# A change to a kernel

A Trainium2 kernel in raw Bass. Each change is traced through the code before it is run; then its result is given, and at the end why.

## The inputs

From the reference program:

~~~python
D_MODEL = 1024
BATCH = 1
SEQ = 256
DEPTH = 1
ATTN_HEAD_DIM = 64
ATTN_HEADS = D_MODEL // ATTN_HEAD_DIM
ATTN_KV_HEADS = ATTN_HEADS // 4
ATTN_GROUP = ATTN_HEADS // ATTN_KV_HEADS
WINDOW = 128
MLSTM_HEADS = 8
MLSTM_V_DIM = D_MODEL // MLSTM_HEADS
MLSTM_QK_DIM = MLSTM_V_DIM // 2
MLSTM_CHUNK = 64
CONV_WIDTH = 4
GATE_SOFTCAP = 15.0
D_FF = ((8 * D_MODEL // 3 + 127) // 128) * 128
FFN_RESIDUAL_WEIGHT = 0.5
NORM_EPS = 1e-6
SZ_AQ = ATTN_HEADS * ATTN_HEAD_DIM
SZ_AK = ATTN_KV_HEADS * ATTN_HEAD_DIM
SZ_AV = ATTN_KV_HEADS * ATTN_HEAD_DIM
SZ_MQ = MLSTM_HEADS * MLSTM_QK_DIM
SZ_MK = MLSTM_HEADS * MLSTM_QK_DIM
SZ_MV = MLSTM_HEADS * MLSTM_V_DIM
SZ_MO = MLSTM_HEADS * MLSTM_V_DIM
SZ_MI = MLSTM_HEADS
SZ_MF = MLSTM_HEADS
SZ_GATES = 2 * D_MODEL
F_OFFSET = SPLIT_POINTS[7]
IN_WIDTH = SPLIT_POINTS[8] + SZ_GATES
MEM_TOKENS = 256
EPS = 1e-6
GLA_HEADS = 4
GLA_DK = 64
GLA_DV = 128
GLA_GATE_RANK = 16
GLA_GATE_NORM = 16.0
GLA_CHUNK = 64
MLA_HEADS = 8
MLA_V = 64
def setup_inputs(seed=0):
    out = dict(first_inputs(seed))
    for name, value in second_inputs(seed + 1).items():
        if name != "x":
            out[name + "_2"] = value
    return out
def setup_inputs(seed=0):
    import zlib
    import numpy as np
    out = dict(_drawn_inputs(seed))
    spreads = {}
    factors = {'attn_sinks': 7.427,
     'mlstm_head_norm': 2.941,
     'norm_mix_2': 3.087,
     'gla_gate_b_2': 2.87,
     'gla_out_norm_2': 7.546,
     'mla_q_a_norm_2': 8.0,
     'mla_kv_a_norm_2': 8.0,
     'mla_q_norm_2': 8.0,
     'mla_k_norm_2': 8.0,
     'norm_xa_2': 8.0,
     'norm_mem_2': 8.0,
     'xa_q_norm_2': 8.0,
     'xa_k_norm_2': 8.0,
     'norm_ffn_2': 13.47,
     'ffn_conv_b_2': 18.749}
    for name, (base, spread) in spreads.items():
        noise = np.random.default_rng([zlib.crc32(name.encode()), seed]).standard_normal(out[name].shape)
        drawn = base * np.exp(spread * noise) if base else spread * noise
        out[name] = __import__('jax').numpy.asarray(drawn.astype(out[name].dtype))
    for name, factor in factors.items():
        out[name] = (out[name] * factor).astype(out[name].dtype)
    return out
~~~

## The kernel

This version passes the check below. Parts that the changes do not touch are left out, as marked.

~~~python
import numpy as np
import concourse.bass as bass
from concourse import mybir
from contextlib import ExitStack
P = 128
T = 256
TB = T // P
D = 1024
DC = D // P
FF = 2816
FC = FF // P
FP = FC // 2
SLAB = 11 * 256
VEC_LOADS, SMALL_LOADS = 27, 12
EPS = 1e-6
NEG = -1.0e30
C_ID, C_ONE = 0, 128
C_PREV, C_OWN, C_ZERO, C_OWN2 = 256, 384, 512, 768
C_RESET, C_GLA, C_HOT = 896, 1152, 1280
C_INV, C_EPS = 1344, 1360
C_ALL = 1361
V_FFN1, V_MIX, V_FFN2, V_FINAL, V_MIX2, V_XA, V_MEM, V_FFN3 = 0, 8, 16, 24, 32, 40, 48, 56
V_BQ, V_BK, V_BMQK, V_BMO, V_BG = 64, 72, 74, 82, 90
V_HEAD, V_GATEB, V_GLA, V_QA, V_KVA, V_XQ, V_XK, V_MLAQ, V_MLAK = 106, 114, 116, 117, 119, 120, 121, 122, 123
# ... lines 25 to 28 left out
I_AQ, I_AK, I_AV, I_MQK, I_MV, I_MO, I_MI, I_G = 0, 1024, 1280, 1536, 2560, 3584, 4608, 4624
# ... lines 30 to 48 left out
    for kind, signals, each, stages in kinds:
        for sig, n in zip(signals, each):
# ... lines 51 to 68 left out
        for sig, n in order:
# ... lines 70 to 73 left out
MIX = 20
# ... lines 75 to 90 left out
def build(nc, A, consts, out):
    f32, f32r, i32 = mybir.dt.float32, mybir.dt.float32r, mybir.dt.int32
    ALU, ACT = mybir.AluOpType, mybir.ActivationFunctionType
    MUL, ADD, SUB, MAX, MIN = ALU.mult, ALU.add, ALU.subtract, ALU.max, ALU.min
    SLAB0, ACC0, SLABS = first_numbers()
    ctx = ExitStack()
    with ctx:
        def sb(name, shape, dt=f32, scope=ctx):
            return scope.enter_context(nc.sbuf_tensor(name, shape, dt))
        sems = {}
        def S(name):
            name = SHARED.get(name, (name, 0))[0]
            if name not in sems:
                sems[name] = ctx.enter_context(nc.semaphore("s_" + name))
            return sems[name]
        def signal(name, count):
            return S(name), SHARED.get(name, (name, 0))[1] + count
# ... lines 108 to 110 left out
        xT = sb("xT", [P, DC, T])
        xn = sb("xn", [P, DC, T])
        sq = sb("sq", [P, 4, 512])
        cst = sb("cst", [P, C_ALL])
        vec = sb("vec", [P, 256])
        std = sb("std", [P, 512])
        rstd = sb("rstd", [P, 512])
        bav = sb("bav", [P, 256])
        with ExitStack() as sc:
            bmv = sb("bmv", [P, 1024], scope=sc)
        with ExitStack() as sc:
# ... lines 122 to 133 stand in the diff
        stmp = sb("stmp", [P, 2, 512])
        vv = sb("vv", [P, 4])
        root = sb("root", [P, 4])
        rcol = sb("rcol", [P, 4])
# ... lines 138 to 166 left out
        alf = sb("alf", [P, TB, 8])
# ... lines 168 to 173 stand in the diff
        rxk = sb("rxk", [P, 2, 4])
# ... lines 175 to 180 left out
        ah = sb("ah", [P, DC, T], f32r)
        al = sb("al", [P, DC, T], f32r)
        with ExitStack() as sc:
            xraw = sb("xraw", [P, TB, D], scope=sc)
        with ExitStack() as sc:
            sigo = sb("sigo", [P, 8, T], scope=sc)
# ... lines 187 to 218 stand in the diff
            hh = sb("hh", [P, FC, T], f32r, scope=sc)
# ... lines 220 to 258 left out
        L = [ctx.enter_context(nc.psum_tensor(f"acc{i}", [P, 512], f32)) for i in range(2)]
        Q = [ctx.enter_context(nc.psum_tensor(f"part{i}", [P, 512], f32)) for i in range(6)]
# ... lines 261 to 270 stand in the diff
            return t[:, 2 * j:2 * j + 2, :].rearrange("p c t -> p (c t)")
        def rpair(t, j):
            return t[:, :, :].rearrange("p c t -> p (c t)")[:, bass.ds(j * 512, 512)]
        def f(ap):
            return ap.bitcast(f32)
# ... lines 276 to 285 stand in the diff
            return ap.rearrange("p (h a) -> p h a", a=1).broadcast_to([P, ap.shape[1], n])
        factor = rstd[:, 0:T].rearrange("p (a t) -> p a t", a=1).broadcast_to([P, 2, T])
# ... lines 288 to 291 left out
        def slab_used(eng, s, i=0, half=1):
            eng.wait_ge(*signal("w_used", 2 * s + half + 1 + 4 * i))
        def acc_freed(eng, n, i=0):
            eng.wait_ge(*signal(f"acc_free{n % 2}", n // 2 + 1 + i))
# ... lines 296 to 326 left out
        def split_hi(act, s, i=0, only=None):
            if s >= SLABS:
                return
            loaded(act, s, i)
            slot = s % 2
            if s in EXTRA:
                slab_used(act, s - 2)
                todo = parts(EXTRA[s], wh, slot)
                for n, (d, r) in enumerate(todo):
                    ins = nc.scalar.activation(d, r, ACT.Copy)
                ins.then_inc(S("w_hi"), 2)
                return
            nk, nw = shape_of(s)
            for half, (a, b) in enumerate(halves(nk)):
                if only is not None and half != only:
                    continue
                if s >= 2:
                    slab_used(act, s - 2, i, half if shape_of(s - 2) == (nk, nw) and s - 2 not in EXTRA else 1)
                nc.scalar.activation(wh[:, slot, a * nw:b * nw], raw[:, slot, a * nw:b * nw],
                                     ACT.Copy).then_inc(S("w_hi"), 1)
        def split_lo(dve, s, i=0, only=None):
            if s >= SLABS:
                return
            slot = s % 2
            if s in EXTRA:
                dve.wait_ge(*signal("w_hi", 2 * s + 2))
                for (d, r), (h, _) in zip(parts(EXTRA[s], wl, slot), parts(EXTRA[s], wh, slot)):
                    ins = nc.vector.tensor_tensor(d, r, f(h), SUB)
                ins.then_inc(S("w_lo"), 2)
                return
            nk, nw = shape_of(s)
            for half, (a, b) in enumerate(halves(nk)):
                if only is not None and half != only:
                    continue
                dve.wait_ge(*signal("w_hi", 2 * s + half + 1 + 4 * i))
                nc.vector.tensor_tensor(wl[:, slot, a * nw:b * nw], raw[:, slot, a * nw:b * nw],
                                        f(wh[:, slot, a * nw:b * nw]), SUB).then_inc(S("w_lo"), 1)
        block = ctx.enter_context(nc.Block())
        @block.sync
        def _(sp):
# ... lines 367 to 370 left out
            def load(s, i, src, kind=None):
                if s >= 2:
                    sp.wait_ge(*signal("w_lo", 2 * s - 2 + 4 * i))
                nk, nw = shape_of(s)
                if kind == "pe":
                    d = raw[:, s % 2, 0:8 * 160].rearrange("p (k c) -> p k c", k=8)
                elif kind == "uq":
                    d = raw[:, s % 2, 0:1536].rearrange("p (k c) -> p k c", k=2)
                elif kind == "ukv":
                    d = raw[:, s % 2, 0:1024]
                else:
                    d = raw[:, s % 2, 0:nk * nw].rearrange("p (k c) -> p k c", k=nk)
                sp.dma_start(d, src).then_inc(S(f"raw{s % 2}"), 16)
            def many(name, w, first):
                s0, count = SLAB0[name], dict((n, c) for n, c, _ in STAGES)[name]
                def body(i):
                    for r in range(2):
                        load(s0 + r, i, w[:, :, bass.ds(first + i * 512 + r * 256, 256)])
                if count > 2:
                    with sp.Fori(0, count // 2) as i:
                        body(i)
                else:
                    body(0)
# ... lines 394 to 417 left out
            def feed_forward(up, down, gate_w, up_w, down_w):
# ... lines 419 to 421 left out
                if s0 == 0:
                    load(0, 0, g[:, :, 0:256])
                    load(1, 0, u[:, :, 0:256])
                    sp.dma_start(cst[:, 256:C_ALL], consts[:, 256:C_ALL]).then_inc(S("consts"), 16)
                    gains_and_biases()
                with sp.Fori(1 if s0 == 0 else 0, FP) as i:
                    for r, w in ((0, g), (1, u)):
                        sp.wait_ge(*signal("w_lo", 2 * (s0 + r) - 2 + 4 * i))
                        d = raw[:, (s0 + r) % 2, 0:2048].rearrange("p (k c) -> p k c", k=8)
                        sp.dma_start(d, w[:, :, bass.ds(i * 256, 256)]).then_inc(S(f"raw{(s0 + r) % 2}"), 16)
                d = down_w.rearrange("(k p) c -> p k c", p=P)
                s0 = SLAB0[down]
                with sp.Fori(0, 4) as i:
                    for r in range(2):
                        load(s0 + r, i, d[:, 11 * r:11 * r + 11, bass.ds(i * 256, 256)])
            feed_forward("f1u", "f1d", A["ffn1_w_gate"][0], A["ffn1_w_up"][0], A["ffn1_w_down"][0])
# ... lines 438 to 450 stand in the diff
            load(s0, 0, win2[:, :, J_CKV:J_CKV + 160], "pe")
            load(s0 + 1, 0, win2[:, :, J_CQ:J_CQ + 256])
# ... lines 453 to 469 left out
        def _(pe):
            mm = nc.tensor.matmul
            def normed_input(st):
                return lambda k: k % 2 == 0 and pe.wait_ge(*signal(st + "_lo", k // 2 + 1))
# ... lines 474 to 559 left out
            def attention(st, units, scores, prob, probT, values, outputs):
# ... lines 561 to 578 left out
                def do_outputs(u):
# ... lines 580 to 582 left out
                    bank = Q[4 + u % 2]
                    for lo, hi, o0, hs in outputs:
                        for b in range(units[u]):
# ... lines 586 to 588 left out
                            ins = mm(bank[lo:hi, o0:o0 + P * len(hs)], v, x, start=b == 0 and o0 == 0,
# ... lines 590 to 612 stand in the diff
            pe.wait_ge(*signal("x_in", 16))
            def transpose_in(src, st, banks=Q[0:4]):
# ... lines 615 to 637 left out
            product(s, 0, 8, n, ah, al)
            open_acc(n + 1)
# ... lines 640 to 657 stand in the diff
                return (aq[p0:p0 + 64, hd // 2, blk * P:(blk + 1) * P],
                        akd[p0:p0 + 64, g, 0:(blk + 1) * P])
            at_scores, at_transposes, at_outputs = attention(
# ... lines 661 to 675 stand in the diff
            for m in range(MIX):
                u, odd = divmod(m, 2)
# ... lines 678 to 734 stand in the diff
            def memory_in(q, r):
# ... lines 736 to 739 left out
            def key_sums():
                pe.wait_ge(*signal("la_sq", 1))
                for b in range(TB):
                    mm(Q[1][:, b:b + 1], sq[:, 2, b * P:(b + 1) * P], ones[:, 0:1], start=b == 0, stop=True,
                       skip_group_check=True)
# ... lines 745 to 1021 left out
        def _(act):
# ... lines 1023 to 1126 left out
            win = A["w_in"][0].rearrange("(k p) c -> p k c", p=P)
# ... lines 1128 to 1150 left out
            feed_forward("f1u", "f1d", "n1", then=sines,
                         part=lambda j: norm_part("n2", V_MIX, from_accs("f1d"), j))
            stage_loop("wq", 4, None, st="n2")
            stage_loop("wkv", 2, None)
            def sigmoid(m):
                name, v, dst, k = ("wmo", V_BMO, sigo, m - 8) if m < 12 else ("wg", V_BG, gate, m - 12)
                acc_freed(act, ACC0[name] + k)
                for half in range(2):
# ... lines 1159 to 1164 stand in the diff
                u, odd = divmod(m, 2)
                split_hi(act, s_mix + m + 1)
# ... lines 1167 to 1169 left out
                    sigmoid(m - 1)
# ... lines 1171 to 1218 stand in the diff
                act.wait_ge(*signal("mg", k + 1))
                A_(pairs(ch, k), mgs[:, :], ACT.Copy).then_inc(S("mg_hi"), 1)
# ... lines 1221 to 1440 left out
            for j in range(2):
                act.wait_ge(*signal("xo_T", 2))
                A_(pairs(mh, j), Q[2 + j][:, :], ACT.Copy).then_inc(S("xo_hi"), 1)
            updating("xo", lambda j: norm_part("n8", V_FFN3, from_accs("xo"), j))
            feed_forward("f3u", "f3d", "n8", conv=True)
            for k in range(2):
                act.wait_ge(*signal("res_ps", 2 * k + 1))
                A_(res[:, k, 0:512], Q[2 * k][:, :], ACT.Copy).then_inc(S("resa"), 1)
        @block.vector
        def _(dve):
            V = nc.vector
            steps = [0]
            def link(ins, n=1):
# ... lines 1454 to 1463 stand in the diff
                    ins = V.scalar_tensor_tensor(xl[:, c, :], src[:, c, :], col(g + c), f(xh[:, c, :]), MUL, SUB)
# ... lines 1465 to 1482 left out
            def lows(st, src, xh, xl, n, j0=0):
                for j in range(n):
                    dve.wait_ge(*signal(st + "_hi", j + 1))
                    V.tensor_tensor(pairs(xl, j0 + j), pairs(src, j0 + j), f(pairs(xh, j0 + j)), SUB)\
                        .then_inc(S(st + "_lo"), 1)
# ... lines 1488 to 1558 left out
            def attention(st, units, prob, scale, mask, yout, sink=None):
# ... lines 1560 to 1583 left out
                def leave(u):
# ... lines 1585 to 1592 stand in the diff
                dve.wait_ge(*signal("x_ps", j + 1))
                V.tensor_copy(pairs(xT, j), Q[j][:, :]).then_inc(S("x_ok"), 1)
# ... lines 1595 to 1598 left out
            def narrow_inputs():
                dve.wait_ge(*signal("vec_ps", 1))
                V.tensor_copy(vec[:, 8:VEC0], Q[4][:, 8:VEC0])
                link(V.tensor_copy(vec[:, P:P + VEC1], Q[4][:, P:P + VEC1]))
# ... lines 1603 to 1610 stand in the diff
                V.tensor_scalar(nsink[:, 0:16], nsink[:, 0:16], -1.0, None, MUL)
# ... lines 1612 to 1676 left out
            conv_in = with_bias("wmqk", lambda k: pad[:, 2 * k:2 * k + 2, 3:T + 3], V_BMQK)
# ... lines 1678 to 1686 stand in the diff
                if m >= 10:
                    dve.wait_ge(*signal("sig", m - 9))
                scaled_out(name, k, two_t(stmp[:, k % 2, :]))
            def conv(c):
                part = std[:, (c % 2) * T:(c % 2 + 1) * T]
# ... lines 1692 to 1699 left out
            def m_gates():
                dve.wait_ge(*signal("m_e", 2))
                link(V.tensor_tensor_scan(Gc[:, :], cst[0:8, C_ONE:C_ONE + 1].broadcast_to([8, T]), lse[:, :], 0.0, MUL, ADD))
                V.scalar_tensor_tensor(ai[:, :], ti[:, 0:T], 15.0, Gc[:, :], MUL, ADD).then_inc(S("m_a"), 1)
                dve.wait_ge(*signal("m_a", 1))
                V.tensor_tensor_scan(Mx[:, :], cst[0:8, C_ONE:C_ONE + 1].broadcast_to([8, T]), ai[:, :], 0.0, MUL, MAX)\
# ... lines 1706 to 1718 stand in the diff
                if not odd and u < 8:
# ... lines 1720 to 1728 stand in the diff
                if not odd and 1 <= u <= 8:
                    leave(u - 1)
                if m == 0:
                    dve.wait_ge(*signal("pad0", 1))
# ... lines 1733 to 1737 left out
                    for_sigmoid(m)
# ... lines 1739 to 1799 stand in the diff
            for k in range(4):
# ... lines 1801 to 1803 left out
                V.tensor_tensor(mgb[:, :], L[n % 2][:, :], pairs(gate, 4 + k), MUL).then_inc(free_sem(n), 1)
                acc_freed(dve, n)
                V.tensor_tensor(mgs[:, :], mgb[:, :], pairs(gate, k), ADD).then_inc(S("mg"), 1)
                dve.wait_ge(*signal("mg_hi", k + 1))
                V.tensor_tensor(pairs(cl, k), mgs[:, :], f(pairs(ch, k)), SUB).then_inc(S("mg_lo"), 1)
# ... lines 1809 to 2122 left out
        def _(pool):
            G = nc.gpsimd
            def norm_pairs(st):
                for j in range(1, 4):
# ... lines 2127 to 2129 left out
                    G.tensor_tensor(sq[:, 0, :], sq[:, 0, :], sq[:, j, :], ADD).then_inc(S(st + "_ps"), 1)
                    if st == "n5":
                        if j > 1:
                            pool.wait_ge(*signal("n5_ps2", j - 1))
                        G.tensor_tensor(pairs(xn, 0), pairs(xn, 0), pairs(xn, j), ADD).then_inc(S("n5_ps2"), 1)
            def feed_forward(up):
                with pool.Fori(0, FP) as i:
                    pool.wait_ge(*signal(up + "_si", i + 1))
                    G.tensor_tensor(two_t(sil[:, :]), two_t(sil[:, :]), factor, MUL).then_inc(S(up + "_sr"), 1)
            norm_pairs("n1")
            feed_forward("f1u")
# ... lines 2141 to 2152 stand in the diff
            feed_forward("f2u")
            norm_pairs("n5")
            pool.wait_ge(*signal("n5_ss", 1))
            G.memset(att[:, :, :], 0.0).then_inc(S("att0"), 1)
# ... lines 2157 to 2160 left out
            G.memset(gpad[:, :, 0:2], 0.0).then_inc(S("gpad0"), 1)
            feed_forward("f3u")
def kernel(**inputs):
# ... lines 2164 to 2167 left out
    for name, a in inputs.items():
        a = np.ascontiguousarray(a)
        arrays[f"in_{name}"] = a
        A[name] = nc.dram_tensor(f"in_{name}", a.shape, mybir.dt.from_np(a.dtype), kind="ExternalInput").ap()
# ... lines 2172 to 2178 left out
~~~

## The check

Each version is built for the chip and then run in the instruction-level simulator with its race detector on. The run must end, and the outputs must be finite and agree with the reference within bounds. A version can fail by a data race, a semaphore race, a deadlock, NaN or inf, wrong values, a read of memory that it has not written, or a refusal by the build. The simulator fills memory that was never written with NaN and refuses most reads of bytes that still belong to an earlier tile.

## Change 1, to the kernel above

~~~diff
--- before.py
+++ after.py
@@ -122,12 +122,10 @@
             xkt = sb("xkt", [P, 2, 512], scope=sc)
         with ExitStack() as sc:
             stt_ = sb("stt_", [P, 3, 2, P], scope=sc)
-        keep = ctx.enter_context(ExitStack())
-        rh = sb("rh", [8, 512], f32r, scope=keep)
-        rl = sb("rl", [8, 512], f32r, scope=keep)
-        idr = sb("idr", [8, 8], f32r)
+        w1 = sb("w1", [P, 8, P])
         nsink = sb("nsink", [P, 32])
         wif = sb("wif", [P, DC, 16])
+        wifw = sb("wifw", [P, DC, 40])
         walr = sb("walr", [P, DC, 16])
         w2g = sb("w2g", [16, 256])
         bif = sb("bif", [8, 4])
@@ -168,6 +166,8 @@
         bet = sb("bet", [P, TB, 8])
         ssq = sb("ssq", [P, TB, 8])
         nF = sb("nF", [P, TB, 8])
+        dcol = sb("dcol", [P, TB, 8])
+        ssm = sb("ssm", [P, TB, 8])
         gss = sb("gss", [P, TB, 4])
         grs = sb("grs", [P, TB, 4])
         xss = sb("xss", [P, 2, 4])
@@ -187,32 +187,31 @@
             gate = sb("gate", [P, 16, T], scope=sc)
             with ExitStack() as s2:
                 aq = sb("aq", [P, 8, T], scope=s2)
-                mv = sb("mv", [P, TB, D], scope=s2)
-                akd = sb("akd", [P, 4, T], scope=s2)
-                av = sb("av", [P, TB, 256], scope=s2)
-                pad = sb("pad", [P, 8, T + 3], scope=s2)
-                gtok = sb("gtok", [P, TB, 16], scope=s2)
-                acol = sb("acol", [P, TB, 8], scope=s2)
-                ti = sb("ti", [8, 512], scope=s2)
-                lse = sb("lse", [8, T], scope=s2)
-                Gc = sb("Gc", [8, T], scope=s2)
-                ai = sb("ai", [8, T], scope=s2)
-                Mx = sb("Mx", [8, T], scope=s2)
-                gm = sb("gm", [8, T], scope=s2)
-                en = sb("en", [8, T], scope=s2)
-                rden = sb("rden", [8, T], scope=s2)
                 with ExitStack() as s3:
                     prob1 = sb("prob1", [P, 2, 4, T], scope=s3)
+                    mv = sb("mv", [P, TB, 8, P + 1], scope=s3)
                     probT1 = sb("probT1", [P, 2, 512], scope=s3)
-                with ExitStack() as s3:
-                    wm = sb("wm", [P, 8, 384], scope=s3)
+                    akd = sb("akd", [P, 4, T], scope=s3)
+                    av = sb("av", [P, TB, 256], scope=s3)
+                    pad = sb("pad", [P, 8, T + 3], scope=s3)
+                    cols = sb("cols", [P, 2, TB, 8], scope=s3)
+                    ecol = sb("ecol", [P, TB, 8], scope=s3)
+                    ti = sb("ti", [8, 512], scope=s3)
+                    lse = sb("lse", [8, T], scope=s3)
+                    Gc = sb("Gc", [8, T], scope=s3)
+                    ai = sb("ai", [8, T], scope=s3)
+                    Mx = sb("Mx", [8, T], scope=s3)
+                    gm = sb("gm", [8, T], scope=s3)
             with ExitStack() as s2:
+                el = sb("el", [P, DC, T], f32r, scope=s2)
+                eh = sb("eh", [P, DC, T], f32r, scope=s2)
                 bh = sb("bh", [P, DC, T], f32r, scope=s2)
                 bl = sb("bl", [P, DC, T], f32r, scope=s2)
+                mgb = sb("mgb", [P, 512], scope=s2)
+                mgs = sb("mgs", [P, 512], scope=s2)
+            with ExitStack() as s2:
                 ch = sb("ch", [P, DC, T], f32r, scope=s2)
                 cl = sb("cl", [P, DC, T], f32r, scope=s2)
-                mgb = sb("mgb", [P, 512], scope=s2)
-                mgs = sb("mgs", [P, 512], scope=s2)
         mo = sb("mo", [P, DC, T], f32r)
         mlo = sb("mlo", [P, DC, T], f32r)
         with ExitStack() as sc:
@@ -261,10 +260,6 @@
         ident = cst[:, C_ID:C_ID + P]
         ones = cst[:, C_ONE:C_ONE + P]
         eps = cst[:, C_EPS:C_EPS + 1]
-        def sel(h):
-            return idr[0:8, h:h + 1].broadcast_to([8, P])
-        def hot(h, rows=P):
-            return cst[0:rows, C_HOT + h * 8:C_HOT + (h + 1) * 8]
         def col(n, lo=0, hi=P):
             return vec[lo:hi, n:n + 1]
         def pairs(t, j):
@@ -276,10 +271,18 @@
         def two_t(ap):
             return ap.rearrange("p (c t) -> p c t", c=2)
         qk = pad[:, :, 3:T + 3]
+        w0 = xn
+        mtok = sq[:, :, :].rearrange("p a t -> p (a t)").rearrange("p (b f) -> p b f", b=TB)
+        rows = nc.dram_tensor("rows", (1, 8 * T), f32, kind="Internal").ap()
+        M_HEADS = ((0, 1, 2), (3, 4, 5), (6, 7))
+        M_BANKS = ((Q[2], Q[3]), (Q[4], Q[5]), (Q[0], Q[1]))
         alr = kr[0:16, :]
         ytok = xn[:, :, :].rearrange("p c t -> p (c t)").rearrange("p (b f) -> p b f", b=TB)
         qsq = xn[:, :, :].rearrange("p (j c) t -> p j (c t)", c=2)
         qd, ki, ke = gq, two_t(cum[:, :]), two_t(zg[:, :])
+        def numer(g, b):
+            n = len(M_HEADS[g])
+            return M_BANKS[g][b][:, 0:n * (P + 1)].rearrange("p (h e) -> p h e", h=n)
         def by_head(ap, n):
             return ap.rearrange("p (h e) -> p h e", h=n)
         def across(ap, n):
@@ -438,13 +441,19 @@
             many("wq", win, I_AQ)
             many("wkv", win, I_AK)
             many("wmqk", win, I_MQK)
-            many("wmv", win, I_MV)
+            for k in range(4):
+                if k == 3:
+                    sp.wait_ge(*signal("m_M", 1))
+                    sp.dma_start(rows[0].rearrange("(h t) -> h t", h=8), Mx[:, :]).then_inc(S("rows_out"), 16)
+                load(SLAB0["wmv"] + k, 0, win[:, :, I_MV + k * 256:I_MV + (k + 1) * 256])
+            sp.wait_ge(*signal("rows_out", 16))
+            sp.dma_start(w0[:, :, :].rearrange("p c t -> p (c t)"), rows.broadcast_to([P, 8 * T])).then_inc(S("rows_in"), 16)
             many("wmo", win, I_MO)
             many("wg", win, I_G)
             many("pa", A["w_proj_attn"][0].rearrange("(k p) c -> p k c", p=P), 0)
             many("pm", A["w_proj_mlstm"][0].rearrange("(k p) c -> p k c", p=P), 0)
             many("wo", A["w_out"][0].rearrange("(k p) c -> p k c", p=P), 0)
-            sp.wait_ge(*signal("m_num", 8))
+            sp.wait_ge(*signal("m_num", 3))
             sp.dma_start(memraw[:, :, :], A["mem_2"][0].rearrange("(b p) c -> p b c", p=P)).then_inc(S("mem_in"), 16)
             feed_forward("f2u", "f2d", A["ffn2_w_gate"][0], A["ffn2_w_up"][0], A["ffn2_w_down"][0])
             s0 = SLAB0["w2"]
@@ -590,23 +599,6 @@
                                      stop=b == units[u] - 1, skip_group_check=True)
                     ins.then_inc(S(st + "_pv"), 1)
                 return do_scores, do_transposes, do_outputs
-            def head_sums(st, x, heads, bank, o0, first, rows=P):
-                for j in range(heads // 2):
-                    pe.wait_ge(*signal(st + "_hs", j + 1))
-                    for c in range(2):
-                        h = 2 * j + c
-                        ins = mm(bank[0:8, o0:o0 + T], hot(h, rows), x[0:rows, j, c * T:(c + 1) * T],
-                                 start=first and h == 0, stop=h == heads - 1, skip_group_check=True)
-                ins.then_inc(S(st + "_ss"), 1)
-            def spread(st, o0, heads, banks, wait):
-                for j in range(heads // 2):
-                    wait(j)
-                    for c in range(2):
-                        h = 2 * j + c
-                        for x in (rh, rl):
-                            ins = mm(banks[j % len(banks)][:, c * T:(c + 1) * T], sel(h), x[0:8, o0:o0 + T],
-                                     start=c == 0 and x is rh, stop=c == 1 and x is rl, skip_group_check=True)
-                    ins.then_inc(S(st + "_sp"), 1)
             pe.wait_ge(*signal("ident", 16))
             pe.wait_ge(*signal("g1_in", 16))
             nc.tensor.transpose(Q[4][:, 0:8], g1raw[0:8, :], cst[0:8, C_ID:C_ID + 8]).then_inc(S("g1_ps"), 1)
@@ -640,18 +632,9 @@
             product(s + 1, 0, 8, n + 1, ah, al, tokens=True)
             def if_products():
                 pe.wait_ge(*signal("narrow", 1))
-                for b in range(TB):
-                    for k in range(DC):
-                        ins = mm(Q[5][:, b * 16:(b + 1) * 16], xT[:, k, b * P:(b + 1) * P], wif[:, k, :],
-                                 start=k == 0 and b == 0, stop=k == DC - 1, skip_group_check=True)
+                for k in range(DC):
+                    ins = mm(Q[5][0:40, 0:T], wifw[:, k, :], xT[:, k, :], start=k == 0, stop=k == DC - 1)
                 ins.then_inc(S("if_ps"), 1)
-            def if_transposes():
-                pe.wait_ge(*signal("if_tok", 1))
-                for g in range(2):
-                    for b in range(TB):
-                        ins = nc.tensor.transpose(Q[4][0:8, g * T + b * P:g * T + (b + 1) * P],
-                                                  gtok[:, b, g * 8:(g + 1) * 8], ident)
-                ins.then_inc(S("if_T"), 1)
             def a_scores(u, h):
                 g, blk = u // 2, u % 2
                 p0, hd = 64 * (h % 2), 4 * g + h
@@ -661,15 +644,50 @@
                 "at", [1, 2] * 4, a_scores, prob1, probT1,
                 lambda u, b, h: av[:, b, (u // 2) * 64:(u // 2 + 1) * 64],
                 [(0, 64, 0, [0, 2]), (64, P, 0, [1, 3])])
-            def m_spread():
-                pe.wait_ge(*signal("m_M", 1))
+            def m_columns():
+                pe.wait_ge(*signal("m_gm", 1))
+                for n, row in enumerate((ai, gm)):
+                    for b in range(TB):
+                        o = 256 + (n * TB + b) * 8
+                        ins = nc.tensor.transpose(Q[5][:, o:o + 8], row[0:8, b * P:(b + 1) * P], cst[0:8, C_ID:C_ID + 8])
+                ins.then_inc(S("m_col"), 1)
+            def m_scores(h):
+                p0 = 64 * (h % 2)
+                bank = Q[h % 6]
+                for b in range(TB):
+                    ks = qk[p0:p0 + 64, 4 + h // 2, b * P:(b + 1) * P]
+                    qs = qk[p0:p0 + 64, h // 2, b * P:T]
+                    ins = mm(bank[:, b * 256:b * 256 + T - b * P], ks, qs, start=b == 0, stop=True, skip_group_check=True)
+                ins.then_inc(S("m_qkT"), 1)
+            def m_scores_first():
+                pe.wait_ge(*signal("m_qk", 1))
+                pe.wait_ge(*signal("at_mx", 32))
+                pe.wait_ge(*signal("at_pt", 8))
                 pe.wait_ge(*signal("at_yo", 8))
-                for b in range(TB):
-                    ins = nc.tensor.transpose(Q[5][:, b * 8:(b + 1) * 8], ai[0:8, b * P:(b + 1) * P], cst[0:8, C_ID:C_ID + 8])
-                ins.then_inc(S("m_acol"), 1)
-                pe.wait_ge(*signal("at_pt", 8))
-                pe.wait_ge(*signal("m_Mr", 1))
-                spread("mm", 0, 8, Q[0:4], lambda j: None)
+                for h in range(6):
+                    m_scores(h)
+            def m_scores_last():
+                pe.wait_ge(*signal("m_S", 2))
+                for h in (6, 7):
+                    m_scores(h)
+            def m_numerators(g):
+                if g == 0:
+                    pe.wait_ge(*signal("pad0", 1))
+                pe.wait_ge(*signal("m_S", (4, 6, 8)[g]))
+                for n, h in enumerate(M_HEADS[g]):
+                    first, second = numer(g, 0)[:, n, :], numer(g, 1)[:, n, :]
+                    mm(first, w0[:, h, 0:P], mv[:, 0, h, :], start=n == 0, stop=True, skip_group_check=True)
+                    mm(second, w0[:, h, P:T], mv[:, 0, h, :], start=n == 0, stop=False, skip_group_check=True)
+                    ins = mm(second, w1[:, h, :], mv[:, 1, h, :], start=False, stop=True, skip_group_check=True)
+                ins.then_inc(S("m_num"), 1)
+            def mlstm_hooks(m):
+                u, odd = divmod(m, 2)
+                if odd and u < 8:
+                    return lambda k: k == 4 and at_transposes(u)
+                return {6: lambda k: k == 6 and m_columns(),
+                        17: lambda k: k == 4 and m_scores_first(),
+                        18: lambda k: (k == 3 and m_scores_last(), k == 6 and m_numerators(0)),
+                        19: lambda k: (k == 2 and m_numerators(1), k == 5 and m_numerators(2))}.get(m)
             s, n = SLAB0["wmqk"], ACC0["wmqk"]
             pe.wait_ge(*signal("keys", 1))
             acc_freed(pe, ACC0["wkv"] + 1)
@@ -678,57 +696,30 @@
                 if not odd and u < 8:
                     at_scores(u)
                 if not odd and 1 <= u <= 8:
-                    if u == 1:
-                        pe.wait_ge(*signal("if_use", 1))
+                    if u == 2:
+                        pe.wait_ge(*signal("if_tok", 1))
+                    if u == 4:
+                        pe.wait_ge(*signal("m_colr", 1))
                     at_outputs(u - 1)
                 if m == 0:
                     if_products()
                 open_acc(n + m)
-                product(s + m, 0, 8, n + m, ah, al, tokens=4 <= m < 8,
-                        before=(lambda k: k == 4 and at_transposes(u)) if odd and u < 8 else None)
-                if m == 0:
-                    if_transposes()
-                elif m == 17:
-                    m_spread()
-            def m_scores(h):
-                p0 = 64 * (h % 2)
-                pe.wait_ge(*signal("m_qk", 1))
-                if h < 4:
-                    pe.wait_ge(*signal("m_D", 4 * (h + 1)))
-                else:
-                    pe.wait_ge(*signal("m_S", h - 3))
-                bank = Q[h % 4]
-                for b in range(TB):
-                    ks = qk[p0:p0 + 64, 4 + h // 2, b * P:(b + 1) * P]
-                    qs = qk[p0:p0 + 64, h // 2, b * P:T]
-                    ins = mm(bank[:, b * 256:b * 256 + T - b * P], ks, qs, start=b == 0, stop=True, skip_group_check=True)
-                ins.then_inc(S("m_qkT"), 1)
-            def m_numerators(h):
-                pe.wait_ge(*signal("m_S", max(h + 1, h // 2 + 5)))
-                bank = Q[h // 2]
-                for b in range(TB):
-                    sc_ = wm[:, h, b * 256:b * 256 + T - b * P]
-                    ins = mm(bank[:, (h % 2) * T + b * P:(h % 2) * T + T], mv[:, b, h * P:(h + 1) * P], sc_,
-                             start=b == 0 and h % 2 == 0, stop=b == 1, skip_group_check=True)
-                    if h == 0 and b == 0:
-                        pe.wait_ge(*signal("m_acolr", 1))
-                    den = mm(Q[5][0:8, b * P:T], hot(h), sc_, start=h == 0 and b == 0, stop=h == 7 and b == 1,
-                             skip_group_check=True)
-                den.then_inc(S("m_num"), 1)
+                product(s + m, 0, 8, n + m, ah, al, tokens=4 <= m < 8, before=mlstm_hooks(m))
             def attention_projection(k):
                 open_acc(ACC0["pa"] + k)
-                product(SLAB0["pa"] + k, 0, 8, ACC0["pa"] + k, ah, al, before=normed_input("at") if k == 0 else None)
-            for h in range(4):
-                m_scores(h)
+                product(SLAB0["pa"] + k, 0, 8, ACC0["pa"] + k, eh, el, before=normed_input("at") if k == 0 else None)
+            def m_transposes():
+                pe.wait_ge(*signal("m_y", 3))
+                for j in range(4):
+                    for c in range(2):
+                        for b in range(TB):
+                            o, h = (c * TB + b) * P, 2 * j + c
+                            ins = nc.tensor.transpose(Q[j][:, o:o + P], mtok[:, b, h * P:(h + 1) * P], ident)
+                    ins.then_inc(S("mo_T"), 1)
             attention_projection(0)
-            for h in range(4, 8):
-                m_scores(h)
-            for h in range(8):
-                m_numerators(h)
             attention_projection(1)
-            head_sums("m", sq, 8, Q[4], 0, True)
+            m_transposes()
             attention_projection(2)
-            spread("mf", 0, 8, Q[0:4], lambda j: pe.wait_ge(*signal("m_r", 1)))
             attention_projection(3)
             by_pairs("pm", "mo", bh, bl)
             by_pairs("wo", "mg", ch, cl)
@@ -1159,6 +1150,18 @@
                     c = 2 * k + half
                     ins = A_(dst[:, c, :], stmp[:, k % 2, half * T:(half + 1) * T], ACT.Sigmoid, bias=col(v + c))
                 ins.then_inc(S("sig"), 1)
+            def m_weights(g):
+                act.wait_ge(*signal("m_D", g + 1))
+                v = w0[:, 4 * g:4 * g + 4, :]
+                A_(v, v, ACT.Exp, scale=-1.0)
+                v = w1[:, 4 * g:4 * g + 4, :]
+                A_(v, v, ACT.Exp, scale=-1.0).then_inc(S("m_w"), 1)
+            def m_squares(g):
+                act.wait_ge(*signal("m_num", g + 1))
+                h0, n = M_HEADS[g][0], len(M_HEADS[g])
+                for b in range(TB):
+                    ins = A_(by_head(mtok[:, b, h0 * P:(h0 + n) * P], n), numer(g, b)[:, :, 0:P], ACT.Square)
+                ins.then_inc(S("m_sq"), 1)
             exps, transposed = attention("at", [1, 2] * 4, prob1, probT1, sinks=True)
             s_mix = SLAB0["wmqk"]
             for m in range(MIX):
@@ -1171,48 +1174,43 @@
                 if odd and u < 8:
                     transposed(u)
                 if m == 1:
-                    act.wait_ge(*signal("if_T", 1))
+                    act.wait_ge(*signal("if_tok", 1))
                     act.wait_ge(*signal("if_b", 1))
-                    A_(ti[:, 0:T], Q[4][0:8, 0:T], ACT.Tanh, bias=bif[:, 2:3], scale=1.0 / 15)
-                    A_(ti[:, T:512], Q[4][0:8, T:512], ACT.Tanh, bias=bif[:, 3:4], scale=1.0 / 15).then_inc(S("if_use"), 1)
+                    A_(ti[:, 0:T], ti[:, 0:T], ACT.Tanh, bias=bif[:, 2:3], scale=1.0 / 15)
+                    A_(ti[:, T:512], ti[:, T:512], ACT.Tanh, bias=bif[:, 3:4], scale=1.0 / 15).then_inc(S("if_use"), 1)
                     act.wait_ge(*signal("if_use", 1))
                     A_(lse[:, :], ti[:, T:512], ACT.Exp, scale=-15.0).then_inc(S("m_e"), 1)
                     act.wait_ge(*signal("m_e", 1))
                     A_(lse[:, :], lse[:, :], ACT.Ln, bias=1.0).then_inc(S("m_e"), 1)
-                elif m == 17:
+                elif m == 8:
+                    act.wait_ge(*signal("m_colr", 1))
+                    A_(ecol[:, :, :], cols[:, 1, :, :], ACT.Exp).then_inc(S("m_en"), 1)
+                elif m in (12, 14):
+                    m_weights(m // 2 - 6)
+                elif m == 16:
                     act.wait_ge(*signal("conv", 32))
                     for j in range(4):
                         ins = A_(qk[:, 2 * j:2 * j + 2, :], qk[:, 2 * j:2 * j + 2, :], ACT.Silu)
                     ins.then_inc(S("m_qk"), 1)
-                elif m == 18:
-                    act.wait_ge(*signal("m_gm", 1))
-                    A_(en[:, :], gm[:, :], ACT.Exp).then_inc(S("m_en"), 1)
-            def m_weights(j):
-                act.wait_ge(*signal("m_D", 4 * j + 4))
-                v = wm[:, 2 * j:2 * j + 2, :]
-                A_(v, v, ACT.Exp, scale=-1.0).then_inc(S("m_w"), 1)
-            m_weights(0)
-            m_weights(1)
-            slab_used(act, s_mix + MIX - 1)
-            for j in range(4):
-                act.wait_ge(*signal("at_yo", 2 * j + 2))
-                A_(pairs(ah, j), pairs(aq, j), ACT.Copy).then_inc(S("at_hi"), 1)
-            m_weights(2)
-            m_weights(3)
+                elif m == 17:
+                    act.wait_ge(*signal("at_yo", 8))
+                    for j in range(4):
+                        A_(pairs(eh, j), pairs(aq, j), ACT.Copy).then_inc(S("at_hi"), 1)
+                elif m == 19:
+                    m_squares(0)
+            m_squares(1)
             sigmoid(MIX - 1)
             s = SLAB0["pa"]
             split_hi(act, s + 1)
+            m_squares(2)
+            act.wait_ge(*signal("m_v", 1))
+            A_(ssm[:, :, :], ssm[:, :, :], ACT.Sqrt, scale=1.0 / P).then_inc(S("m_sd"), 1)
             split_hi(act, s + 2)
-            for j in range(4):
-                act.wait_ge(*signal("m_nu", j + 1))
-                A_(sq[:, j, :], pairs(xn, j), ACT.Square).then_inc(S("m_hs"), 1)
             split_hi(act, s + 3)
-            act.wait_ge(*signal("m_v", 1))
-            A_(gm[:, :], gm[:, :], ACT.Sqrt, bias=eps[0:8, :]).then_inc(S("m_sd"), 1)
-            split_hi(act, s + 4)
             for j in range(4):
                 act.wait_ge(*signal("mo_y", j + 1))
                 A_(pairs(bh, j), pairs(xn, j), ACT.Copy).then_inc(S("mo_hi"), 1)
+            split_hi(act, s + 4)
             s = SLAB0["pm"]
             for k in range(4):
                 split_hi(act, s + k + 1)
@@ -1454,10 +1452,6 @@
                 ins.then_inc(S("dve_step"), 1)
                 steps[0] += 1
                 dve.wait_ge(*signal("dve_step", steps[0]))
-            def row_parts(r, sig, o0=0):
-                n = r.shape[1]
-                link(V.tensor_copy(rh[:, o0:o0 + n], r))
-                V.tensor_tensor(rl[:, o0:o0 + n], r, f(rh[:, o0:o0 + n]), SUB).then_inc(S(sig), 1)
             def norm_low(st, g, j, src=xT, xh=ah, xl=al):
                 dve.wait_ge(*signal(st + "_hi", j + 1))
                 for c in (2 * j, 2 * j + 1):
@@ -1585,8 +1579,6 @@
                     dve.wait_ge(*signal(st + "_pv", u + 1))
                     yout(u, Q[4 + u % 2]).then_inc(S(st + "_yo"), 1)
                 return maxima, divide, leave
-            dve.wait_ge(*signal("ident", 16))
-            V.tensor_copy(idr[:, :], cst[0:8, C_ID:C_ID + 8]).then_inc(S("idr"), 1)
             dve.wait_ge(*signal("g1_ps", 1))
             V.tensor_copy(vec[:, 0:8], Q[4][:, 0:8]).then_inc(S("g1_ok"), 1)
             for j in range(4):
@@ -1603,8 +1595,10 @@
                 V.tensor_scalar(vec[:, V_FIN32:V_FIN32 + 8], vec[:, V_FINAL:V_FINAL + 8], 1.0 / 32, None, MUL)
                 link(V.tensor_tensor(vec[:, V_MIX2:V_MIX2 + 8], vec[:, V_MIX2:V_MIX2 + 8], vec[:, V_FINAL:V_FINAL + 8], MUL))
                 dve.wait_ge(*signal("small_in", 16 * SMALL_LOADS))
-                gc = vec[:, V_MIX:V_MIX + 8].rearrange("p (c a) -> p c a", a=1).broadcast_to([P, 8, 16])
-                V.tensor_tensor(wif[:, :, :], wif[:, :, :], gc, MUL).then_inc(S("narrow"), 1)
+                gc = vec[:, V_MIX:V_MIX + 8].rearrange("p (c a) -> p c a", a=1).broadcast_to([P, 8, 8])
+                V.memset(wifw[:, :, 8:32], 0.0)
+                V.tensor_tensor(wifw[:, :, 0:8], wif[:, :, 0:8], gc, MUL)
+                V.tensor_tensor(wifw[:, :, 32:40], wif[:, :, 8:16], gc, MUL).then_inc(S("narrow"), 1)
                 V.tensor_copy(gk1[0:64, :], col(V_MLAK, 0, 64))
                 V.memset(gk1[64:96, :], 1.0)
                 V.tensor_scalar(bif[:, 2:4], bif[:, 0:2], 1.0 / 15, None, MUL).then_inc(S("if_b"), 1)
@@ -1678,9 +1672,9 @@
             def values_out(k):
                 slab_used(dve, SLAB0["wmv"] + k)
                 for b in range(TB):
-                    ins = V.scalar_tensor_tensor(mv[:, b, k * 256:(k + 1) * 256],
-                                                 L[(ACC0["wmv"] + k) % 2][:, b * 256:(b + 1) * 256],
-                                                 rcol[:, b:b + 1], bmv[:, k * 256:(k + 1) * 256], MUL, ADD)
+                    ins = V.scalar_tensor_tensor(mv[:, b, 2 * k:2 * k + 2, 0:P],
+                                                 by_head(L[(ACC0["wmv"] + k) % 2][:, b * 256:(b + 1) * 256], 2),
+                                                 rcol[:, b:b + 1], by_head(bmv[:, k * 256:(k + 1) * 256], 2), MUL, ADD)
                 ins.then_inc(free_sem(ACC0["wmv"] + k), 1)
             def for_sigmoid(m):
                 name, k = ("wmo", m - 8) if m < 12 else ("wg", m - 12)
@@ -1706,13 +1700,58 @@
                     .then_inc(S("m_M"), 1)
                 dve.wait_ge(*signal("m_M", 1))
                 V.tensor_tensor(gm[:, :], Gc[:, :], Mx[:, :], SUB).then_inc(S("m_gm"), 1)
-            def m_exponents(heads):
-                for h in heads:
-                    dve.wait_ge(*signal("mm_sp", h // 2 + 1))
+            def m_exponents(part):
+                if part == 0:
+                    dve.wait_ge(*signal("rows_in", 16))
+                    acc_freed(dve, ACC0["wmv"] + 3)
+                    for h in range(8):
+                        a = cols[:, 0, 1, h:h + 1]
+                        ins = V.tensor_scalar(w1[:, h, :], w0[:, h, P:T], a, a, MAX, SUB)
+                    ins.then_inc(S("m_D1"), 1)
+                    return
+                dve.wait_ge(*signal("m_D1", 1))
+                for h in range(4 * part - 4, 4 * part):
+                    a = cols[:, 0, 0, h:h + 1]
+                    ins = V.tensor_scalar(w0[:, h, :], w0[:, h, :], a, a, MAX, SUB)
+                ins.then_inc(S("m_D"), 1)
+            def m_weighted(h):
+                dve.wait_ge(*signal("m_qkT", h + 1))
+                dve.wait_ge(*signal("m_mask", h // 4 + 1))
+                V.scalar_tensor_tensor(w0[:, h, :], Q[h % 6][:, 0:T], 0.125, w0[:, h, :], MUL, MUL)
+                V.scalar_tensor_tensor(w1[:, h, :], Q[h % 6][:, T:T + P], 0.125, w1[:, h, :], MUL, MUL).then_inc(S("m_S"), 1)
+            def m_sums(g):
+                h0, n = M_HEADS[g][0], len(M_HEADS[g])
+                heads = slice(h0, h0 + n)
+                dve.wait_ge(*signal("m_sq", g + 1))
+                if g == 0:
+                    dve.wait_ge(*signal("m_en", 1))
+                for b in range(TB):
+                    den = numer(g, b)[:, :, P]
+                    ins = V.scalar_tensor_tensor(dcol[:, b, heads], den, -1.0, ecol[:, b, heads], MUL, MAX)
+                link(ins)
+                for b in range(TB):
+                    ins = V.tensor_tensor(dcol[:, b, heads], dcol[:, b, heads], numer(g, b)[:, :, P], MAX)
+                link(ins)
+                for b in range(TB):
+                    ins = V.tensor_reduce(ssm[:, b, heads], by_head(mtok[:, b, h0 * P:(h0 + n) * P], n),
+                                          axis=mybir.AxisListType.X, op=ADD)
+                link(ins)
+            def m_normed():
+                dve.wait_ge(*signal("m_sd", 1))
+                link(V.reciprocal(ssm[:, :, :], ssm[:, :, :]))
+                for g, heads in enumerate(M_HEADS):
+                    h0, n = heads[0], len(heads)
                     for b in range(TB):
-                        a = acol[:, b, h:h + 1]
-                        V.tensor_scalar(wm[:, h, b * 256:b * 256 + T - b * P], Q[h // 2][:, (h % 2) * T + b * P:(h % 2) * T + T],
-                                        a, a, MAX, SUB).then_inc(S("m_D"), 1)
+                        ins = V.tensor_tensor(by_head(mtok[:, b, h0 * P:(h0 + n) * P], n), numer(g, b)[:, :, 0:P],
+                                              across(ssm[:, b, h0:h0 + n], P), MUL)
+                    ins.then_inc(S("m_y"), 1)
+            def m_gated():
+                for j in range(4):
+                    dve.wait_ge(*signal("mo_T", j + 1))
+                    for c in range(2):
+                        h = 2 * j + c
+                        ins = V.scalar_tensor_tensor(xn[:, h, :], Q[j][:, c * T:(c + 1) * T], col(V_HEAD + h), sigo[:, h, :], MUL, MUL)
+                    ins.then_inc(S("mo_y"), 1)
             s_mix = SLAB0["wmqk"]
             for m in range(MIX):
                 u, odd = divmod(m, 2)
@@ -1720,9 +1759,8 @@
                     maxima(u)
                 if m == 0:
                     dve.wait_ge(*signal("if_ps", 1))
-                    for b in range(TB):
-                        ins = V.tensor_scalar(gtok[:, b, :], Q[5][:, b * 16:(b + 1) * 16], rcol[:, b:b + 1], None, MUL)
-                    ins.then_inc(S("if_tok"), 1)
+                    V.tensor_tensor(ti[:, 0:T], Q[5][0:8, 0:T], rstd[0:8, 0:T], MUL)
+                    V.tensor_tensor(ti[:, T:512], Q[5][32:40, 0:T], rstd[32:40, 0:T], MUL).then_inc(S("if_tok"), 1)
                 split_lo(dve, s_mix + m + 1)
                 if not odd and u < 8:
                     divide(u)
@@ -1739,61 +1777,42 @@
                 if m == 3:
                     m_gates()
                     dve.wait_ge(*signal("biased", 8))
+                elif m == 6:
+                    dve.wait_ge(*signal("m_col", 1))
+                    V.tensor_copy(cols[:, :, :, :].rearrange("p n b h -> p (n b h)"), Q[5][:, 256:288]).then_inc(S("m_colr"), 1)
+                    dve.wait_ge(*signal("m_colr", 1))
                 elif 8 <= m < 16:
                     conv(m - 8)
-                    if m == 8:
-                        row_parts(Mx[:, :], "m_Mr")
+                    if m in (9, 11, 13):
+                        m_exponents((m - 9) // 2)
+                elif m == 17:
+                    for h in range(6):
+                        m_weighted(h)
                 elif m == 18:
-                    dve.wait_ge(*signal("m_acol", 1))
-                    V.tensor_copy(acol[:, :, :].rearrange("p b h -> p (b h)"), Q[5][:, 0:16]).then_inc(S("m_acolr"), 1)
-                    dve.wait_ge(*signal("m_acolr", 1))
-                    m_exponents(range(0, 4))
+                    lows("at", aq, eh, el, 4)
+                    for h in (6, 7):
+                        m_weighted(h)
                 elif m == 19:
-                    m_exponents(range(4, 8))
-            def m_weighted(h):
-                dve.wait_ge(*signal("m_qkT", h + 1))
-                dve.wait_ge(*signal("m_mask", h // 2 + 1))
-                V.scalar_tensor_tensor(wm[:, h, :], Q[h % 4][:, 0:384], 0.125, wm[:, h, :], MUL, MUL)\
-                    .then_inc(S("m_S"), 1)
+                    m_sums(0)
             def attention_out(k):
                 slab_used(dve, SLAB0["pa"] + k)
                 V.tensor_tensor(pairs(gate, k), L[(ACC0["pa"] + k) % 2][:, :], pairs(gate, k), MUL)\
                     .then_inc(free_sem(ACC0["pa"] + k), 1)
-            lows("at", aq, ah, al, 4)
-            for h in range(4):
-                m_weighted(h)
+            m_sums(1)
+            split_lo(dve, SLAB0["pa"] + 1)
+            m_sums(2)
+            link(V.scalar_tensor_tensor(dcol[:, :, :], dcol[:, :, :], P * EPS, dcol[:, :, :], MUL, MUL))
+            V.tensor_tensor(ssm[:, :, :], ssm[:, :, :], dcol[:, :, :], ADD).then_inc(S("m_v"), 1)
+            m_normed()
             dve.wait_ge(*signal("sig", 12))
-            split_lo(dve, SLAB0["pa"] + 1)
             attention_out(0)
-            for h in range(4, 8):
-                m_weighted(h)
-            for j in range(4):
-                dve.wait_ge(*signal("m_num", 2 * j + 2))
-                V.tensor_copy(pairs(xn, j), Q[j][:, :]).then_inc(S("m_nu"), 1)
             split_lo(dve, SLAB0["pa"] + 2)
-            dve.wait_ge(*signal("m_num", 8))
-            dve.wait_ge(*signal("m_en", 1))
-            link(V.scalar_tensor_tensor(rden[:, :], Q[5][0:8, 0:T], -1.0, en[:, :], MUL, MAX))
-            link(V.tensor_tensor(rden[:, :], rden[:, :], Q[5][0:8, 0:T], MAX))
-            link(V.reciprocal(rden[:, :], rden[:, :]))
-            link(V.tensor_tensor(gm[:, :], rden[:, :], rden[:, :], MUL))
             attention_out(1)
-            dve.wait_ge(*signal("m_ss", 1))
-            V.scalar_tensor_tensor(gm[:, :], Q[4][0:8, 0:T], 1.0 / P, gm[:, :], MUL, MUL).then_inc(S("m_v"), 1)
             split_lo(dve, SLAB0["pa"] + 3)
-            dve.wait_ge(*signal("m_sd", 1))
-            link(V.reciprocal(en[:, :], gm[:, :]))
-            link(V.tensor_tensor(rden[:, :], rden[:, :], en[:, :], MUL))
-            row_parts(rden[:, :], "m_r")
+            m_gated()
+            lows("mo", xn, bh, bl, 4)
             attention_out(2)
-            for j in range(4):
-                dve.wait_ge(*signal("mf_sp", j + 1))
-                link(V.tensor_tensor(pairs(xn, j), Q[j][:, :], pairs(xn, j), MUL))
-                for h in (2 * j, 2 * j + 1):
-                    ins = V.scalar_tensor_tensor(xn[:, h, :], xn[:, h, :], col(V_HEAD + h), sigo[:, h, :], MUL, MUL)
-                ins.then_inc(S("mo_y"), 1)
             split_lo(dve, SLAB0["pm"])
-            lows("mo", xn, bh, bl, 4)
             attention_out(3)
             acc_freed(dve, ACC0["pa"] + 2)
             acc_freed(dve, ACC0["pa"] + 3)
@@ -2141,12 +2160,13 @@
             norm_pairs("n2")
             pool.wait_ge(*signal("n2_ps", 3))
             pool.wait_ge(*signal("n2_ss", 1))
+            G.memset(mv[:, :, :, P:P + 1], 1.0)
             G.memset(pad[:, :, 0:3], 0.0).then_inc(S("pad0"), 1)
-            for j in range(4):
-                pool.wait_ge(*signal("m_w", j + 1))
-                for c in (0, 256):
-                    v = wm[:, 2 * j:2 * j + 2, c:c + P]
-                    ins = G.affine_select(out=v, in_=v, pattern=[[0, 2], [1, P]], compare_op=ALU.is_ge, fill=0.0,
+            for g in range(2):
+                pool.wait_ge(*signal("m_w", g + 1))
+                for w in (w0, w1):
+                    v = w[:, 4 * g:4 * g + 4, 0:P]
+                    ins = G.affine_select(out=v, in_=v, pattern=[[0, 4], [1, P]], compare_op=ALU.is_ge, fill=0.0,
                                           base=0, channel_multiplier=-1)
                 ins.then_inc(S("m_mask"), 1)
             norm_pairs("n3")
~~~

### Trace

1. The hunks in order.
   - Tensors: `rh`, `rl`, `idr` go; `w1`, `wifw`, `dcol`, `ssm` come.
   - The mixer scopes are re-laid: `mv` gains a 129th column, and `el`/`eh` lie over `aq`/`prob1`.
   - `sel` and `hot` go; views `w0 = xn` and `mtok` over `sq`, DRAM `rows`, and `numer` come.
   - SP: `wmv` loads unrolled, the `rows` round trip, `m_num` 3.
   - PE: `if_products` becomes [40, 256] in Q[5]; hooks at m = 6, 17, 18, 19; `m_transposes`.
   - ACT: `m_weights`, `m_squares`, new slots for Silu and the `eh` copies.
   - DVE: `ti`, `cols`, exponents, sums, norm and gate.
   - Pool: ones column, two mask rounds.

2. Space and overlays. Permanent growth is 4096 + 1280 + 128 bytes against 4128 removed. The scope with `aq` runs aq 0, prob1 8192, mv 16384 (8256 bytes), probT1 24640, akd 28736, av 32832, pad 34880, cols 43168, ecol 43296, ending at 50528. Before, it ended at 52512. Overlay: el 0, eh 8192, bh 16384, bl 24576, mgb 32768, mgs 34816. So el is byte for byte aq and eh is prob1. ACT writes eh after `at_yo` 8, so every transpose of prob1 is past. `lows("at", aq, eh, el, 4)` subtracts in place, each pair after its `at_hi`. bh and bl are written only after `mo_y`, which follows `mo_T`, `m_y` 3 and all numerators: mv and qk are dead. ch/cl over el/eh are written after `mg`, which needs pm products queued behind all pa products. Overlays close.

3. Gate rows. `wifw` columns 0:8 and 32:40 are scaled and 8:32 zeroed before `narrow`, by one DVE queue with the increment on the last. The product gives input-gate rows at partitions 0..7 and forget-gate rows at 32..39 of Q[5]. Multiplying by `rstd[32:40, 0:T]` and writing partitions 0..7 has one PSUM and one SBUF input, starting in quadrant 1; the two-SBUF-input rule of the Trainium skill's VectorE page is not touched. Is Q[5] reused early? `at_outputs(1)` runs at u = 2, behind `if_tok` 1. Q[4], used at u = 1, is no longer involved.

4. Columns. At m = 6, k = 6, PE waits `m_gm` 1 and transposes ai and gm into Q[5][:, 256:288]. Could DVE still be reading Q[5] in `leave(1)`? `m_gm` comes from DVE trip 3 and `leave(1)` from trip 4, so that wait alone is not enough. Product 6, however, uses slab s_mix+6, whose `w_lo` DVE raises in trip 5, behind `leave(1)`. The Trainium skill's PSUM page gives VectorE a strict FIFO queue. The next user, `at_outputs(3)` at u = 4, waits `m_colr` 1. DVE trip 6 waits `m_col` only after `split_lo` of slab 7 and `leave(2)`; PE issues both `at_outputs(2)` and the hook without needing anything later from DVE. No cycle. The copy's (n b h) order matches o = 256 + (2n+b)*8.

5. `rows`. SP waits `m_M` 1 and stores Mx; after slab wmv+3 it waits `rows_out` 16, then broadcasts 2048 floats to every partition of w0. The skill's DMA page makes the full 16 the sign of landing, and both signals serve one DMA each. Loading wmv+3 late holds nothing before trip 6; `m_M` needs DVE trip 3. Any earlier xn users would sit in omitted lines; the broadcast follows the mixer gates, which follow n2.

6. Weights. DVE trip 9 waits `rows_in` and reads w0[:, h, 128:256] into w1 with block-1 columns; trips 11 and 13 rewrite w0 in place behind `m_D1`. max(M,a)-a, then Exp with scale -1, gives exp(a-max(M,a)). ACT trip 12 waits `m_D` 1 and trip 14 `m_D` 2, each produced one trip earlier. Pool masks the first 128 columns of four heads of w0 and w1, keeping t-s >= 0: correct diagonals. `m_mask` reaches 2, and DVE asks h//4+1.

7. Scores. PE 17 waits `m_qk` (ACT 16, needing `conv` 32 = 8 x 4 from DVE 15), `at_pt` 8, `at_yo` 8 (DVE 16) and `at_mx` 32. The increments of `at_mx` are in omitted lines; eight units of four heads give 32, and nothing printed contradicts it. Heads 0..5 fill Q[0..5], 384 columns each. DVE 17 consumes them, raising `m_S` to 6. PE 18: heads 6, 7 into Q[0], Q[1] after `m_S` 2; numerators(0) into Q[2], Q[3] after `m_S` 4. PE 19: numerators(1) into Q[4], Q[5] after 6, numerators(2) into Q[0], Q[1] after 8. Every old reader of a bank is counted. DVE 18 first needs product 18, whose hook needs only DVE 17; product 19's hook needs DVE 18's `m_S` 8. No cycle.

8. Accumulation in Q[3], heads 0, 1, 2 at columns 0, 129, 258 (387 in all): start on head 0's w0 product clears the bank's bits, w1 adds, head 1's w0 product finds clear bits and overwrites, w1 adds. No second start clears an open sum. This is the first idiom of the skill's PSUM page. The ones column is ordered by `pad0`, raised by a later Pool instruction; the pad memset's `pad0` is an increment on that later instruction only. Could a Q7 core lag? Completion there is over all eight cores, and each core finishes its part of the ones memset before its part of the next, so `pad0` covers both.

9. Normalising. ACT squares each group into mtok behind `m_num`; DVE waits `m_sq`, takes max(-den, e) then max with den, linked, then reduces. ssm + 128*eps*d^2, divided by 128 under the root, equals mean square + eps*d^2: algebraically the old formula. `m_normed` waits `m_sd`, links the reciprocal, has one PSUM input, and raises `m_y` to 3. sq's former reader is n2's sum, finished before the mixer.

10. Tail. PE runs pa 0 and 1, waits `m_y` 3, transposes into Q[0..3]; those banks' last DVE reads are under `m_y`. ACT: `m_squares(1)`, sigmoid(19), split pa+1, `m_squares(2)`, `m_v`, split pa+2, pa+3, then `mo_hi`. DVE: sums(1), low pa+1, sums(2), `m_v`, normed, out 0, low pa+2, out 1, low pa+3, gated, lows mo, out 2. pa 2 needs acc pa 0 free, raised in out 0; low pm needs split pa+4, which follows `mo_y`. No wait points forward. `sig` 12 is waited before `sigo` or `gate` is read. xn overwrites w0 only behind `mo_T`.

11. `memraw` after `m_num` 3: could it meet ecol, which `m_sums(2)` reads after that count? SP first loads wo's slabs, which wait on `w_lo` raised by DVE well after `m_sums(2)`. Ordered by that.

12. Weighing: no fault was followed to failure. The riskiest new access is the Q[5] column transposes beside `leave(1)`, closed by slab s_mix+6's `w_lo`. What remains open lies in omitted lines: the `at_mx` total, any earlier users of xn, and any leftover use of a removed name. The forecast is that the version passes.

Verdict before the run: it passes the check (chance of passing: 77 in 100).

### Result

The version passed the check. It also gave the right result on a Trainium2 chip.

## Why change 1 passed

A near version failed with a data race:

~~~text
PsumBankConflict: PSUM bank conflict (core 0): DVE READ(part2) and the earlier Activation READ(part2) both use PSUM bank 4, partitions 0-31, and nothing orders them: the earlier instruction is Activation instruction #271 and engine DVE is only synchronized with Activation instructions through #268.
Prior Instruction I-6965 : ACT Activation wait:S[s_m_num]>=1 out=[dt.float32@sq_set:[[2048, 128], [1, 384]]] in=[dt.float32@part2_set:[[512, 128], [129, 3], [1, 128]], 0, 1, 0] func=ActivationFunctionType.Square 
[cut]
~~~

From that version to this one:

~~~diff
--- before.py
+++ after.py
@@ -1723,5 +1723,5 @@
                 h0, n = M_HEADS[g][0], len(M_HEADS[g])
                 heads = slice(h0, h0 + n)
-                dve.wait_ge(*signal("m_num", g + 1))
+                dve.wait_ge(*signal("m_sq", g + 1))
                 if g == 0:
                     dve.wait_ge(*signal("m_en", 1))
@@ -1733,5 +1733,4 @@
                     ins = V.tensor_tensor(dcol[:, b, heads], dcol[:, b, heads], numer(g, b)[:, :, P], MAX)
                 link(ins)
-                dve.wait_ge(*signal("m_sq", g + 1))
                 for b in range(TB):
                     ins = V.tensor_reduce(ssm[:, b, heads], by_head(mtok[:, b, h0 * P:(h0 + n) * P], n),
~~~

The easiest place to break is the pair `m_squares` on ACT and `m_sums` on DVE. Both read the banks of `numer(g, b)`: ACT squares columns 0 to 127 of each head, and DVE takes the denominator in column 128. Both would be ready as soon as `m_num` reaches g + 1. The columns differ, but the bank and the partitions are the same. The Trainium skill's PSUM page makes bank × quadrant the unit of conflict, and it counts two reads.

The line that keeps them apart is `dve.wait_ge(*signal("m_sq", g + 1))` at the head of `m_sums`, ahead of the first read of `numer`. `m_sq` is raised by the last square of the group, after both banks have been read on ACT's in-order queue. ACT itself waited `m_num`, so the numerators are also complete for DVE.

The near version waited `m_num` there and `m_sq` only before the reduction. Its message names an ACT Square with `S[s_m_num]>=1` reading `part2`, which is `numer(0, 0)`, against an unordered DVE read of `part2`, likely the `den` read.

Neighbouring groups use other banks: Q[2]/Q[3], Q[4]/Q[5], Q[0]/Q[1]. `m_normed` reads all six only after `m_sd`, behind every square.

The trace in hindsight. The forecast was right. Step 9 comes nearest: it has the deciding order, "DVE waits `m_sq`, takes max", but uses it for the values in `mtok`. It does not ask whether ACT and DVE may read one bank together, which is the fault the near version had. Step 12 instead ranks the Q[5] column transposes as riskiest.



The `at_mx` total of step 7 and any earlier `xn` users of step 5 rested on left-out lines. The passing run shows that these waits complete and that no race or leftover removed name stops the build or the run.

To carry over. When a change lets ScalarE and VectorE both read a matmul result in PSUM, check that one engine's first read waits for the other's last read of that bank, even where the columns are disjoint and both only read.
